# A change to a kernel

A Trainium2 kernel in Tile. Each change is traced through the code before it is run; then its result is given, and at the end why.

## The inputs

From the reference program:

~~~python
D_MODEL = 2048
BATCH = 1
SEQ = 256
DEPTH = 1
D_CONV = D_MODEL // 2
CONV_WIDTH = 3
N_HEADS = 16
N_KV_HEADS = 4
HEAD_DIM = 64
D_ATTN = N_HEADS * HEAD_DIM
D_KV = N_KV_HEADS * HEAD_DIM
WINDOW = 128
BLOCK = 128
ROPE_THETA = 10000.0
N_BRANCH = 2
D_FF = 5632
EPS = 1e-6
SPLIT_SIZES = (D_CONV, D_CONV, D_CONV, D_ATTN, D_KV, D_KV, D_MODEL, D_MODEL)
SPLIT_POINTS = tuple(int(p) for p in np.cumsum(SPLIT_SIZES)[:-1])
D_IN_PROJ = int(sum(SPLIT_SIZES))
kernel_name = "hybrid_gated_shortconv_swa_convffn"
_drawn_inputs = setup_inputs
def setup_inputs(seed: int = 0) -> dict:
    key = jax.random.key(seed)
    ks = jax.random.split(key, 16)
    f32 = jnp.float32
    def nrm(k, shape, fan_in):
        return jax.random.normal(k, shape, f32) * (fan_in ** -0.5)
    x = jax.random.normal(ks[0], (BATCH, SEQ, D_MODEL), f32)
    return {
        "x": x,
        "norm_mix_g": 1.0 + 0.02 * jax.random.normal(ks[1], (DEPTH, D_MODEL), f32),
        "w_in": nrm(ks[2], (DEPTH, D_MODEL, D_IN_PROJ), D_MODEL),
        "b_gate": 0.02 * jax.random.normal(ks[3], (DEPTH, N_BRANCH * D_MODEL), f32),
        "conv_a_w": nrm(ks[4], (DEPTH, CONV_WIDTH, D_CONV), CONV_WIDTH),
        "w_out_a": nrm(ks[5], (DEPTH, D_CONV, D_MODEL), D_CONV),
        "sink_logits": 0.5 * jax.random.normal(ks[6], (DEPTH, N_HEADS), f32),
        "w_o_attn": nrm(ks[7], (DEPTH, D_ATTN, D_MODEL), D_ATTN),
        "w_mix_out": nrm(ks[8], (DEPTH, D_MODEL, D_MODEL), D_MODEL),
        "norm_ffn_g": 1.0 + 0.02 * jax.random.normal(ks[9], (DEPTH, D_MODEL), f32),
        "ffn_w_up": nrm(ks[10], (DEPTH, D_MODEL, 2 * D_FF), D_MODEL),
        "ffn_conv_w": nrm(ks[11], (DEPTH, CONV_WIDTH, 2 * D_FF), CONV_WIDTH),
        "ffn_conv_b": 0.02 * jax.random.normal(ks[12], (DEPTH, 2 * D_FF), f32),
        "ffn_w_down": nrm(ks[13], (DEPTH, D_FF, D_MODEL), D_FF),
        "norm_final_g": 1.0 + 0.02 * jax.random.normal(ks[14], (D_MODEL,), f32),
    }
def setup_inputs(seed=0):
    import zlib
    import numpy as np
    out = dict(_drawn_inputs(seed))
    spreads = {}
    factors = {'norm_mix_g': 2.88,
     'b_gate': 8.0,
     'sink_logits': 64.0,
     'norm_ffn_g': 12.908,
     'ffn_conv_b': 13.439,
     'norm_final_g': 7.759}
    for name, (base, spread) in spreads.items():
        noise = np.random.default_rng([zlib.crc32(name.encode()), seed]).standard_normal(out[name].shape)
        drawn = base * np.exp(spread * noise) if base else spread * noise
        out[name] = __import__('jax').numpy.asarray(drawn.astype(out[name].dtype))
    for name, factor in factors.items():
        out[name] = (out[name] * factor).astype(out[name].dtype)
    return out
~~~

## The kernel

This version passes the check below. Lines that stand in the diff are not repeated here, as marked.

~~~python
from contextlib import ExitStack
import concourse.bass as bass
import concourse.tile as tile
from concourse import mybir
from concourse._compat import with_exitstack
F32 = mybir.dt.float32
F32R = mybir.dt.float32r
AF = mybir.ActivationFunctionType
ALU = mybir.AluOpType
AX = mybir.AxisListType
PSUM = bass.MemoryType.PSUM
P = 128
D = 2048
T = 256
KT = D // P
D_CONV = 1024
HEADS = 16
HD = 64
D_FF = 5632
FT = D_FF // P
EPS = 1e-6
WINDOW = 128
THETA = 10000.0
CH = 8
V_GMIX = 0
V_GFFN = V_GMIX + KT
V_GFIN = V_GFFN + KT
V_BGATE = V_GFIN + KT
V_CONVA = V_BGATE + 2 * KT
V_FCW = V_CONVA + 3 * 8
V_FCB = V_FCW + 3 * 2 * FT
V_SINK = V_FCB + 2 * FT
V_END = V_SINK + HEADS
# ... lines 34 to 45 stand in the diff
    lin = ctx.enter_context(tc.tile_pool(name="lin", bufs=4, space=PSUM))
    aps = ctx.enter_context(tc.tile_pool(name="aps", bufs=1, space=PSUM))
    x = cpool.tile([P, KT, T], F32, tag="x", name="x")
# ... lines 49 to 370 stand in the diff
    inv = np.float32(THETA) ** (-np.arange(half, dtype=np.float32) / np.float32(half))
    ang = (np.arange(T, dtype=np.float32)[:, None] * inv[None, :]).astype(np.float32).astype(np.float64)
    p = np.arange(P)
    c = np.zeros((P, C_END), np.float32)
# ... lines 375 to 383 stand in the diff
    import numpy as np
    def tiles(w):
        k, n = w.shape
        return np.ascontiguousarray(w.reshape(k // P, P, n // P, P).transpose(2, 1, 0, 3))
    def cols(v):
        return v.reshape(-1, P).T
    w = a["w_in"][0]
    cv, dc = 3 * D_CONV, D_CONV
    q0, k0, v0, g0 = cv, cv + 1024, cv + 1280, cv + 1536
    heads = [h for pair in PAIRS for h in pair]
    order = list(range(k0, k0 + 256)) + list(range(v0, v0 + 256))
    for h in heads:
        order += range(q0 + HD * h, q0 + HD * (h + 1))
    for j in range(8):
        for base in (dc, 2 * dc, 0):
            order += range(base + P * j, base + P * (j + 1))
    order += range(g0, g0 + 2 * D)
    up = []
    for i in range(FT):
        up += list(range(P * i, P * (i + 1))) + list(range(D_FF + P * i, D_FF + P * (i + 1)))
    att = [HD * h + d for h in heads for d in range(HD)]
    f32 = np.float32
    vec = np.concatenate(
        [
            cols(a["norm_mix_g"][0]),
            cols(a["norm_ffn_g"][0]),
            cols(a["norm_final_g"]),
            cols(a["b_gate"][0]),
            cols(a["conv_a_w"][0]),
            cols(a["ffn_conv_w"][0]),
            cols(a["ffn_conv_b"][0]),
            np.broadcast_to(a["sink_logits"][0], (P, HEADS)),
        ],
        axis=1,
    )
    return {
        "xT": np.ascontiguousarray(a["x"][0].T.reshape(KT, P, T).transpose(1, 0, 2)),
        "w_in": tiles(w[:, order]),
        "w_oa": tiles(a["w_out_a"][0]),
        "w_o": tiles(a["w_o_attn"][0][att, :]),
        "w_mix": tiles(a["w_mix_out"][0]),
        "w_up": tiles(a["ffn_w_up"][0][:, up]),
        "w_dn": tiles(a["ffn_w_down"][0]),
        "vec": np.ascontiguousarray(vec),
        "cst": _constants(),
    }
def kernel(**inputs):
    import numpy as _np
    import concourse.bacc as _bacc
    import concourse.tile as _tile
    from concourse.bass_utils import run_bass_kernel_spmd as _run
    nc = _bacc.Bacc("TRN2", target_bir_lowering=False, num_devices=1)
    arrays, args = {}, []
    for name, a in _layout({k: _np.asarray(v) for k, v in inputs.items()}).items():
        arrays[f"in_{name}_dram"] = a
        args.append(nc.dram_tensor(f"in_{name}_dram", a.shape, F32, kind="ExternalInput").ap())
    args.append(nc.dram_tensor("out_0_dram", (P, KT, T), F32, kind="ExternalOutput").ap())
    with _tile.TileContext(nc) as tc:
        hybrid_block_kernel(tc, *args)
    r = _run(nc, [arrays], core_ids=[0])
    o = r.results[0]["out_0_dram"]
    return _np.ascontiguousarray(o.transpose(2, 1, 0)).reshape(1, T, D)
~~~

## The check

Each version is built for the chip and then run in the instruction-level simulator with its race detector on. The run must end, and the outputs must be finite and agree with the reference within bounds. A version can fail by a data race, a semaphore race, a deadlock, NaN or inf, wrong values, a read of memory that it has not written, or a refusal by the build. The simulator fills memory that was never written with NaN and refuses most reads of bytes that still belong to an earlier tile. Tile gives a tile its slot at its first write; tiles of one tag take their slots in the order in which the code first writes them, while other ready work may be reordered; a deadlock over slots is found when the kernel is built. The race detector takes semaphore waits and drains, with what follows from them, as order. Queue order serves between TensorE's matmuls and transposes, except in the row-tile case below; on another engine it does not order a compute instruction's write after an earlier compute instruction's read, whatever the distance. It also counts as data races, when nothing orders them, two engines on one PSUM bank and 32-partition quadrant, reads included; two matmuls from different row tiles of one tiling mode into one bank and quadrant; and two Pool instructions in which different Q7 cores both read or both write the same 16 partitions, the cores being counted from each operand's start partition. A wait on an engine's compute instruction covers its earlier compute instructions. Most reads of SBUF or PSUM bytes last written under another tensor's name are refused, padding included.

## Change 1, to the kernel above

~~~diff
--- before.py
+++ after.py
@@ -34,12 +34,13 @@
 C_COS = 0
 C_SIN = C_COS + T
 C_MASK = C_SIN + T
-C_ID = C_MASK + 2 * T
+C_ID = C_MASK + T
 C_END = C_ID + P
 PAIRS = [(t, 4 + t) for t in range(4)] + [(8 + t, 12 + t) for t in range(4)]
 @with_exitstack
 def hybrid_block_kernel(ctx: ExitStack, tc: tile.TileContext, xT, w_in, w_oa, w_o, w_mix, w_up, w_dn, vec, cst, out):
     nc = tc.nc
+    ctx.enter_context(tc.manual_schedule())
     cpool = ctx.enter_context(tc.tile_pool(name="cpool", bufs=1))
     wpool = ctx.enter_context(tc.tile_pool(name="wpool", bufs=4))
     spool = ctx.enter_context(tc.tile_pool(name="spool", bufs=2))
@@ -49,322 +50,429 @@
     vt = cpool.tile([P, V_END], F32, tag="vt", name="vt")
     ct = cpool.tile([P, C_END], F32, tag="ct", name="ct")
     ones = cpool.tile([P, P], F32, tag="ones", name="ones")
-    nc.vector.memset(ones, 1.0 / D)
+    eps = cpool.tile([P, 1], F32, tag="eps", name="eps")
+    nsink = cpool.tile([P, HEADS], F32, tag="nsink", name="nsink")
     ident = ct[:, C_ID : C_ID + P]
-    nc.sync.dma_start(vt, vec)
     def col(i):
         return vt[:, i : i + 1]
-    def load(src, n):
-        raw = wpool.tile([P, CH, P], F32, tag="raw", name="raw")
-        nc.sync.dma_start(raw[:, :n, :], src)
-        hi = wpool.tile([P, CH, P], F32R, tag="whi", name="whi")
-        lo = wpool.tile([P, CH, P], F32R, tag="wlo", name="wlo")
-        nc.scalar.copy(hi[:, :n, :], raw[:, :n, :])
-        nc.vector.tensor_tensor(lo[:, :n, :], raw[:, :n, :], hi[:, :n, :], op=ALU.subtract)
-        return hi, lo
+    due, active = [], []
+    now, count = [0], [0]
+    def at(n, fn):
+        due.append((n, count[0], fn))
+        count[0] += 1
+    def later(n, fn):
+        at(now[0] + n, fn)
+    def begin(fn, *args):
+        g = fn(*args)
+        if hasattr(g, "send") and next(g, 0) != 0:
+            active.append(g)
+    def step():
+        for g in list(active):
+            if next(g, 0) == 0:
+                active.remove(g)
+    def finish():
+        while active:
+            step()
+    def run_due():
+        step()
+        while True:
+            ready = sorted(d for d in due if d[0] <= now[0])
+            if not ready:
+                return
+            due.remove(ready[0])
+            begin(ready[0][2])
+    FETCH, HI, LO = 5, 3, 2
+    def run(groups):
+        chunks = []
+        for size, jobs, pre in groups:
+            n = jobs[0][1]
+            for k0 in range(0, n, size):
+                for i, job in enumerate(jobs):
+                    chunks.append((job, k0, min(size, n - k0), pre if i == 0 else None))
+        raws, his, los, banks = {}, {}, {}, {}
+        def fetch(c):
+            (w, *_), k0, kn, pre = chunks[c]
+            if pre is not None:
+                pre(0, k0, kn)
+            raws[c] = wpool.tile([P, CH, P], F32, tag="raw", name="raw")
+            nc.sync.dma_start(raws[c][:, :kn, :], w[:, k0 : k0 + kn, :])
+        def high(c):
+            _, k0, kn, pre = chunks[c]
+            if pre is not None:
+                pre(1, k0, kn)
+            his[c] = wpool.tile([P, CH, P], F32R, tag="whi", name="whi")
+            nc.scalar.copy(his[c][:, :kn, :], raws[c][:, :kn, :])
+        def low(c):
+            _, k0, kn, pre = chunks[c]
+            if pre is not None:
+                pre(2, k0, kn)
+            los[c] = wpool.tile([P, CH, P], F32R, tag="wlo", name="wlo")
+            nc.vector.tensor_tensor(los[c][:, :kn, :], raws.pop(c)[:, :kn, :], his[c][:, :kn, :], op=ALU.subtract)
+        nxt = 0
+        for c, (job, k0, kn, _) in enumerate(chunks):
+            while nxt <= c + FETCH:
+                for fn, i in ((fetch, nxt), (high, nxt - FETCH + HI), (low, nxt - FETCH + LO)):
+                    if 0 <= i < len(chunks):
+                        fn(i)
+                nxt += 1
+            _, n, rhs, epi = job
+            if k0 == 0:
+                banks[id(job)] = lin.tile([P, 2 * T], F32, tag="ps", name="ps")
+            ps = banks[id(job)]
+            hi, lo = his.pop(c), los.pop(c)
+            for k in range(k0, k0 + kn):
+                a, i, last = rhs(k), k - k0, k == n - 1
+                if not last:
+                    nc.tensor.matmul(ps, hi[:, i, :], a, start=k == 0, stop=False)
+                nc.tensor.matmul(ps[:, 0:T], lo[:, i, :], a[:, 0:T], start=False, stop=False)
+                if last:
+                    nc.tensor.matmul(ps, hi[:, i, :], a, start=False, stop=True)
+            now[0] += 1
+            run_due()
+            if k0 + kn == n:
+                begin(epi, banks.pop(id(job)))
+        finish()
     def split(dst, src):
         nc.scalar.copy(dst[:, 0:T], src)
+        yield 1
         nc.vector.tensor_tensor(dst[:, T : 2 * T], src, dst[:, 0:T], op=ALU.subtract)
-    jobs = []
-    LOOK = 3
-    state = {"chunks": [], "next": 0}
-    def run(jobs):
-        chunks = []
-        for j, (src, n, rhs, epi) in enumerate(jobs):
-            for k0 in range(0, n, CH):
-                chunks.append((j, k0, min(CH, n - k0)))
-        loaded = {}
-        nxt = 0
-        ps = None
-        for c, (j, k0, kn) in enumerate(chunks):
-            while nxt < len(chunks) and nxt <= c + LOOK:
-                jj, kk, nn = chunks[nxt]
-                loaded[nxt] = load(jobs[jj][0][:, kk : kk + nn, :], nn)
-                nxt += 1
-            src, n, rhs, epi = jobs[j]
-            if k0 == 0:
-                ps = lin.tile([P, 2 * T], F32, tag="ps", name="ps")
-            hi, lo = loaded.pop(c)
-            for k in range(k0, k0 + kn):
-                a = rhs(k)
-                i = k - k0
-                if k < n - 1:
-                    nc.tensor.matmul(ps, hi[:, i, :], a, start=k == 0, stop=False)
-                    nc.tensor.matmul(ps[:, 0:T], lo[:, i, :], a[:, 0:T], start=False, stop=False)
-                else:
-                    nc.tensor.matmul(ps[:, 0:T], lo[:, i, :], a[:, 0:T], start=False, stop=False)
-                    nc.tensor.matmul(ps, hi[:, i, :], a, start=False, stop=True)
-            if k0 + kn == n:
-                epi(ps)
-    def total(ps, name="tot"):
+    def gsplit_hi(dst, src, g):
+        nc.scalar.mul(dst[:, 0:T], src, g)
+    def gsplit_lo(dst, src, g):
+        nc.vector.scalar_tensor_tensor(dst[:, T : 2 * T], src, g, dst[:, 0:T], op0=ALU.mult, op1=ALU.subtract)
+    def total(ps, dst=None):
         b = spool.tile([P, T], F32, tag="evb", name="evb")
         nc.scalar.copy(b, ps[:, T : 2 * T])
-        t = spool.tile([P, T], F32, tag="evt", name=name)
-        nc.vector.tensor_tensor(t, ps[:, 0:T], b, op=ALU.add)
-        return t
-    def inv_rms(acc, name):
+        yield 1
+        if dst is None:
+            dst = spool.tile([P, T], F32, tag="evt", name="evt")
+        nc.vector.tensor_tensor(dst, ps[:, 0:T], b, op=ALU.add)
+        return dst
+    def inv_rms(parts, name):
         ps = aps.tile([P, 2 * T], F32, tag="tp", name="nps")
-        nc.tensor.matmul(ps[:, 0:T], ones, acc, start=True, stop=True)
-        v = spool.tile([P, T], F32, tag="evb", name="nv")
+        for i, a in enumerate(parts):
+            nc.tensor.matmul(ps[:, 0:T], ones, a, start=i == 0, stop=i == len(parts) - 1)
+        ln = spool.tile([P, T], F32, tag="evb", name="ln")
+        nc.scalar.activation(ln, ps[:, 0:T], AF.Ln, bias=eps)
+        v = spool.tile([P, T], F32, tag="evt", name="nv")
         nc.vector.tensor_scalar(v, ps[:, 0:T], EPS, None, op0=ALU.add)
-        s = spool.tile([P, T], F32, tag="evt", name="ns")
-        nc.scalar.activation(s, v, AF.Sqrt)
-        r0 = spool.tile([P, T], F32, tag="sq", name="nr")
-        nc.vector.reciprocal(r0, s)
-        t = spool.tile([P, T], F32, tag="evt", name="nt")
+        r0 = spool.tile([P, T], F32, tag="sq", name="r0")
+        nc.scalar.activation(r0, ln, AF.Exp, scale=-0.5)
+        t = spool.tile([P, T], F32, tag="evs", name="nt")
         nc.vector.tensor_tensor(t, r0, r0, op=ALU.mult)
-        nc.vector.tensor_tensor(t, t, v, op=ALU.mult)
-        nc.vector.tensor_scalar(t, t, -0.5, 1.5, op0=ALU.mult, op1=ALU.add)
+        nc.vector.scalar_tensor_tensor(t, t, -0.5, v, op0=ALU.mult, op1=ALU.mult)
         r = cpool.tile([P, T], F32, tag="r", name=name)
-        nc.vector.tensor_tensor(r, r0, t, op=ALU.mult)
+        nc.vector.scalar_tensor_tensor(r, t, 1.5, r0, op0=ALU.add, op1=ALU.mult)
         return r
     def conv3(dst, src, w0, w1, w2, bias):
         if bias is None:
-            nc.vector.tensor_scalar(dst, src, w1, None, op0=ALU.mult)
+            nc.scalar.mul(dst, src, w1)
         else:
             nc.scalar.activation(dst, src, AF.Identity, bias=bias, scale=w1)
+        yield 1
         nc.vector.scalar_tensor_tensor(dst[:, 1:T], src[:, 0 : T - 1], w0, dst[:, 1:T], op0=ALU.mult, op1=ALU.add)
         nc.vector.scalar_tensor_tensor(
             dst[:, 0 : T - 1], src[:, 1:T], w2, dst[:, 0 : T - 1], op0=ALU.mult, op1=ALU.add
         )
-    xs = cpool.tile([P, KT, 2 * T], F32R, tag="A", name="xs")
-    acc1 = spool.tile([P, T], F32, tag="acc", name="acc1", bufs=1)
-    def gsplit(dst, src, g):
-        nc.scalar.mul(dst[:, 0:T], src, g)
-        nc.vector.scalar_tensor_tensor(dst[:, T : 2 * T], src, g, dst[:, 0:T], op0=ALU.mult, op1=ALU.subtract)
-    for c in range(4):
-        nc.scalar.dma_start(x[:, 4 * c : 4 * c + 4, :], xT[:, 4 * c : 4 * c + 4, :])
-    nc.scalar.dma_start(ct, cst)
-    def norm_x():
-        for k in range(KT):
-            gsplit(xs[:, k, :], x[:, k, :], col(V_GMIX + k))
     def sumsq(k, src, acc):
-        sq = spool.tile([P, T], F32, tag="sq", name="sq")
-        nc.gpsimd.tensor_tensor(sq if k else acc, src, src, op=ALU.mult)
+        sq = spool.tile([P, T], F32, tag="sq", name="sq") if k else acc
+        nc.gpsimd.tensor_tensor(sq, src, src, op=ALU.mult)
         if k:
             nc.gpsimd.tensor_tensor(acc, acc, sq, op=ALU.add)
-    norm_x()
-    for k in range(KT):
-        sumsq(k, x[:, k, :], acc1)
-    B = cpool.tile([P, 2 * 8, 2 * T], F32R, tag="B", name="ya_att")
-    yin, att = B[:, 0:8, :], B[:, 8:16, :]
-    ms = None
-    with tc.tile_pool(name="p1", bufs=1) as p1:
-        gates = p1.tile([P, 2 * KT, T], F32, tag="gates", name="gates")
-        qk = p1.tile([P, 10, T], F32, tag="qk", name="qk")
-        vtok = p1.tile([P, 2, T], F32, tag="vtok", name="vtok")
-        rr = {}
-        def r1():
-            if "r" not in rr:
-                rr["r"] = inv_rms(acc1, "r1")
-            return rr["r"]
-        def scaled(ps, dst=None):
-            t = total(ps)
-            if dst is None:
-                dst = spool.tile([P, T], F32, tag="evs", name="evs")
-            nc.vector.tensor_tensor(dst, t, r1(), op=ALU.mult)
-            return dst
-        def epi_qk(i):
-            def f(ps):
-                scaled(ps, qk[:, i, :])
-                if i == 1:
-                    rope(0, 2)
-                elif i > 1 and i % 4 == 1:
-                    rope(i - 3, i + 1)
-            return f
-        def rope(a, b):
-            rot = p1.tile([P, 4, T], F32, tag="rot", name="rot")
-            for s, d in ((32, 0), (0, 32), (96, 64), (64, 96)):
-                nc.gpsimd.dma_start(rot[d : d + 32, 0 : b - a, :], qk[s : s + 32, a:b, :])
-            for i in range(a, b):
-                nc.gpsimd.tensor_tensor(rot[:, i - a, :], rot[:, i - a, :], ct[:, C_SIN : C_SIN + T], op=ALU.mult)
-                nc.gpsimd.tensor_tensor(qk[:, i, :], qk[:, i, :], ct[:, C_COS : C_COS + T], op=ALU.mult)
-                nc.gpsimd.tensor_tensor(qk[:, i, :], qk[:, i, :], rot[:, i - a, :], op=ALU.add)
-        def epi_v(i):
-            def f(ps):
-                v = scaled(ps)
-                tp = aps.tile([P, 2, T], F32, tag="tp", name="vtp")
-                for b in range(2):
-                    nc.tensor.transpose(tp[:, b, 0:P], v[:, b * P : (b + 1) * P], ident)
-                nc.vector.tensor_copy(vtok[:, :, i * P : (i + 1) * P], tp[:, :, 0:P])
-            return f
-        probs = {}
-        def att_scores(t):
-            kv = t // 4
-            sc = [aps.tile([P, 2, T], F32, tag=f"s{e}", name=f"s{e}") for e in range(2)]
+    nc.scalar.dma_start(vt[:, 0:V_BGATE], vec[:, 0:V_BGATE])
+    nc.vector.memset(ones, 1.0 / D)
+    nc.vector.memset(eps, EPS)
+    nc.scalar.preload_act_table_set("natural_log_exp_and_others")
+    xs = cpool.tile([P, KT, 2 * T], F32R, tag="A", name="xs")
+    sq1 = cpool.tile([P, KT, T], F32, tag="B", name="sq1")
+    def pre_x(stage, k0, kn):
+        if stage == 0 and k0 == 0:
+            for a, b in ((0, 2), (2, 4), (4, 8), (8, 12), (12, 16)):
+                if a == 8:
+                    nc.sync.dma_start(vt[:, V_BGATE:], vec[:, V_BGATE:])
+                nc.sync.dma_start(x[:, a:b, :], xT[:, a:b, :])
+            nc.sync.dma_start(ct, cst)
+        for k in range(k0, k0 + kn):
+            if stage == 1:
+                gsplit_hi(xs[:, k, :], x[:, k, :], col(V_GMIX + k))
+            elif stage == 2:
+                gsplit_lo(xs[:, k, :], x[:, k, :], col(V_GMIX + k))
+        if stage == 2:
+            nc.scalar.square(sq1[:, k0 : k0 + kn, :], x[:, k0 : k0 + kn, :])
+            if k0:
+                nc.gpsimd.tensor_tensor(sq1[:, 0:4, :], sq1[:, 0:4, :], sq1[:, k0 : k0 + kn, :], op=ALU.add)
+    rr = {}
+    def r1():
+        nc.gpsimd.tensor_tensor(sq1[:, 0:2, :], sq1[:, 0:2, :], sq1[:, 2:4, :], op=ALU.add)
+        rr["r"] = inv_rms([sq1[:, 0, :], sq1[:, 1, :]], "r1")
+        nc.vector.tensor_scalar(nsink, vt[:, V_SINK : V_SINK + HEADS], -1.0, None, op0=ALU.mult)
+    p0 = ctx.enter_context(ExitStack())
+    box = {}
+    def scaled(ps, dst=None):
+        t = yield from total(ps)
+        if dst is None:
+            dst = spool.tile([P, T], F32, tag="evs", name="evs")
+        nc.vector.tensor_tensor(dst, t, rr["r"], op=ALU.mult)
+        return dst
+    p1 = p0.enter_context(tc.tile_pool(name="p1", bufs=1))
+    qs = p1.tile([P, 8, 2, T], F32R, tag="qs", name="qs")
+    kh = p1.tile([P, 2, 2, T], F32R, tag="kh", name="kh")
+    kl = p1.tile([P, 2, 2, T], F32R, tag="kl", name="kl")
+    vtok = p1.tile([P, 2, T], F32, tag="vtok", name="vtok")
+    def rope(raw):
+        rot = p1.tile([P, 2, T], F32, tag="rot", name="rot")
+        for s, d in ((32, 0), (0, 32), (96, 64), (64, 96)):
+            nc.gpsimd.dma_start(rot[d : d + 32], raw[s : s + 32])
+        for i in range(2):
+            nc.gpsimd.tensor_tensor(raw[:, i, :], raw[:, i, :], ct[:, C_COS : C_COS + T], op=ALU.mult)
+            nc.gpsimd.tensor_tensor(rot[:, i, :], rot[:, i, :], ct[:, C_SIN : C_SIN + T], op=ALU.mult)
+            nc.gpsimd.tensor_tensor(raw[:, i, :], raw[:, i, :], rot[:, i, :], op=ALU.add)
+    def move(dst, src):
+        nc.gpsimd.dma_start(dst.bitcast(F32), src.bitcast(F32))
+    def rope_k(raw):
+        rope(raw)
+        for _ in range(3):
+            yield 1
+        for e in range(2):
+            nc.scalar.copy(kh[:, :, e, :], raw)
+        yield 1
+        for e in range(2):
+            nc.vector.tensor_tensor(kl[:, :, e, :], raw, kh[:, :, e, :], op=ALU.subtract)
+        for a in (kh, kl):
+            move(a[64:128, :, 0, :], a[0:64, :, 0, :])
+            move(a[0:64, :, 1, :], a[64:128, :, 1, :])
+    def rope_q(raw, t):
+        rope(raw)
+        for _ in range(3):
+            yield 1
+        for e in range(2):
+            nc.scalar.copy(qs[:, t : t + 2, e, :], raw)
+        yield 1
+        lo = p1.tile([P, 2, T], F32R, tag="qlo", name="qlo")
+        nc.vector.tensor_tensor(lo, raw, qs[:, t : t + 2, 0, :], op=ALU.subtract)
+        move(qs[64:128, t : t + 2, 0, :], lo[0:64])
+        move(qs[0:64, t : t + 2, 1, :], lo[64:128])
+    def epi_qk(i, ps):
+        if i % 2 == 0:
+            box["qk"] = p1.tile([P, 2, T], F32, tag="qkraw", name="qkraw", bufs=2)
+        raw = box["qk"]
+        yield from scaled(ps, raw[:, i % 2, :])
+        if i == 1:
+            yield from rope_k(raw)
+        elif i % 2 == 1:
+            yield from rope_q(raw, i - 3)
+    def epi_v(i, ps):
+        v = p1.tile([P, T], F32, tag="vraw", name="vraw", bufs=2)
+        yield from scaled(ps, v)
+        yield 1
+        tp = aps.tile([P, 2, T], F32, tag="tp", name="vtp")
+        for b in range(2):
+            nc.tensor.transpose(tp[:, b, 0:P], v[:, b * P : (b + 1) * P], ident)
+        yield 1
+        nc.scalar.copy(vtok[:, :, i * P : (i + 1) * P], tp[:, :, 0:P])
+    probs = {}
+    mask = ct[:, C_MASK : C_MASK + T]
+    def att_scores(t, e):
+        kv = t // 4
+        sc = aps.tile([P, 2, T], F32, tag=f"s{e}", name=f"s{e}")
+        for n in range(2):
+            q = qs[:, t, e, n * P : (n + 1) * P]
+            nc.tensor.matmul(sc[:, n, :], q, kh[:, kv, e, :], start=True, stop=False)
+            nc.tensor.matmul(sc[:, n, :], q, kl[:, kv, e, :], start=False, stop=True)
+        h = PAIRS[t][e]
+        sink, ns = col(V_SINK + h), nsink[:, h : h + 1]
+        flat = sc.rearrange("p n t -> p (n t)")
+        nc.vector.tensor_tensor(flat[:, P : 3 * P], flat[:, P : 3 * P], mask, op=ALU.add)
+        st = p1.tile([P, 8], F32, tag="st", name="st", bufs=4)
+        mx, nm, den, es = (st[:, 2 * i : 2 * i + 2] for i in range(4))
+        nc.vector.tensor_reduce(mx, sc, axis=AX.X, op=ALU.max, negate=True)
+        nc.vector.tensor_scalar(nm, mx, HD**-0.5, ns, op0=ALU.mult, op1=ALU.min)
+        yield 1
+        p = p1.tile([P, 2, T], F32, tag="p", name="p", bufs=3)
+        for n in range(2):
+            nc.scalar.activation(
+                p[:, n, :], sc[:, n, :], AF.Exp, bias=nm[:, n : n + 1], scale=HD**-0.5, accum_out=den[:, n : n + 1]
+            )
+        nc.scalar.activation(es, nm, AF.Exp, bias=sink)
+        yield 1
+        nc.vector.tensor_tensor(den, den, es, op=ALU.add)
+        nc.vector.reciprocal(den, den)
+        for n in range(2):
+            nc.vector.tensor_scalar(p[:, n, :], p[:, n, :], den[:, n : n + 1], None, op0=ALU.mult)
+        probs[t, e] = p
+    def att_turn(t, e):
+        p = probs.pop((t, e))
+        tp = aps.tile([P, 2, T], F32, tag="tp", name="ptp")
+        for b in range(2):
             for n in range(2):
-                for e in range(2):
-                    h = slice(64 * e, 64 * e + 64)
-                    nc.tensor.matmul(
-                        sc[e][:, n, :], qk[h, 2 + t, n * P : (n + 1) * P], qk[h, kv, :], start=True, stop=True
-                    )
+                nc.tensor.transpose(tp[:, b, n * P : (n + 1) * P], p[:, n, b * P : (b + 1) * P], ident)
+        yield 1
+        pT = p1.tile([P, 2, T], F32, tag="pT", name="pT", bufs=2)
+        nc.scalar.copy(pT, tp)
+        probs[t, e] = pT
+    def att_out(t):
+        kv = t // 4
+        o = aps.tile([P, 2 * T], F32, tag="av", name="av")
+        pT = [probs.pop((t, e)) for e in range(2)]
+        for b in range(2):
             for e in range(2):
-                sink = col(V_SINK + PAIRS[t][e])
-                p = p1.tile([P, 2, T], F32, tag="p", name="p", bufs=3)
-                probs[t, e] = p
-                msk = ct[:, C_MASK : C_MASK + 2 * T].rearrange("p (n t) -> p n t", n=2)
-                nc.vector.scalar_tensor_tensor(p, sc[e], HD**-0.5, msk, op0=ALU.mult, op1=ALU.add)
-                st = p1.tile([P, 8], F32, tag="st", name="st", bufs=4)
-                mx, nm, den, es = (st[:, 2 * i : 2 * i + 2] for i in range(4))
-                nc.vector.tensor_reduce(mx, p, axis=AX.X, op=ALU.max)
-                nc.vector.tensor_scalar(nm, mx, sink, -1.0, op0=ALU.max, op1=ALU.mult)
-                for n in range(2):
-                    nc.scalar.activation(
-                        p[:, n, :], p[:, n, :], AF.Exp, bias=nm[:, n : n + 1], accum_out=den[:, n : n + 1]
-                    )
-                nc.scalar.activation(es, nm, AF.Exp, bias=sink)
-                nc.vector.tensor_tensor(den, den, es, op=ALU.add)
-                nc.vector.reciprocal(den, den)
-                for n in range(2):
-                    nc.vector.tensor_scalar(p[:, n, :], p[:, n, :], den[:, n : n + 1], None, op0=ALU.mult)
-        def att_out(t):
-            kv = t // 4
-            o = aps.tile([P, 2 * T], F32, tag="av", name="av")
-            for e in range(2):
-                p = probs.pop((t, e))
-                tp = aps.tile([P, 2, T], F32, tag="tp", name="ptp")
-                for b in range(2):
-                    for n in range(2):
-                        nc.tensor.transpose(tp[:, b, n * P : (n + 1) * P], p[:, n, b * P : (b + 1) * P], ident)
-                pT = p1.tile([P, 2, T], F32, tag="pT", name="pT", bufs=2)
-                nc.scalar.copy(pT, tp)
                 v0 = 128 * kv + 64 * e
-                for b in range(2):
-                    nc.tensor.matmul(
-                        o[64 * e : 64 * e + 64, 0:T], vtok[:, b, v0 : v0 + HD], pT[:, b, :], start=b == 0, stop=b == 1
-                    )
-            split(att[:, t, :], o[:, 0:T])
-        tasks = []
-        for t in range(9):
-            if t < 8:
-                tasks.append(lambda t=t: att_scores(t))
-            if t > 0:
-                tasks.append(lambda t=t: att_out(t - 1))
-        conv = {}
-        def epi_conv(j, what):
-            def f(ps):
-                z = p1.tile([P, T], F32, tag="cvz", name=f"cv{what}", bufs=4)
-                scaled(ps, z)
-                conv[what] = z
-                if what == "v":
-                    u = conv["c"]
-                    nc.vector.tensor_tensor(u, u, z, op=ALU.mult)
-                    y = p1.tile([P, T], F32, tag="cvz", name="cvy", bufs=4)
-                    conv3(y, u, col(V_CONVA + j), col(V_CONVA + 8 + j), col(V_CONVA + 16 + j), None)
-                    conv["y"] = y
-                elif what == "b":
-                    y = conv["y"]
-                    nc.vector.tensor_tensor(y, y, z, op=ALU.mult)
-                    split(yin[:, j, :], y)
-                if tasks:
-                    tasks.pop(0)()
-            return f
-        def epi_gate(i):
-            def f(ps):
-                z = scaled(ps)
-                nc.scalar.activation(gates[:, i, :], z, AF.Sigmoid, bias=col(V_BGATE + i))
-                if tasks:
-                    tasks.pop(0)()
-            return f
-        def epi_ya(m):
-            def f(ps):
-                t = total(ps)
-                nc.vector.tensor_tensor(gates[:, m, :], gates[:, m, :], t, op=ALU.mult)
-            return f
-        xr = lambda k: xs[:, k, :]
-        m = 0
-        for i in range(2):
-            jobs.append((w_in[m], KT, xr, epi_qk(i)))
-            m += 1
-        for i in range(2):
-            jobs.append((w_in[m], KT, xr, epi_v(i)))
-            m += 1
-        for i in range(8):
-            jobs.append((w_in[m], KT, xr, epi_qk(2 + i)))
-            m += 1
-        for j in range(8):
-            for what in "cvb":
-                jobs.append((w_in[m], KT, xr, epi_conv(j, what)))
-                m += 1
-        for i in range(2 * KT):
-            jobs.append((w_in[m], KT, xr, epi_gate(i)))
-            m += 1
-        for m in range(KT):
-            jobs.append((w_oa[m], 8, lambda k: yin[:, k, :], epi_ya(m)))
-        box = {}
-        def merged():
-            if "m" not in box:
-                box["m"] = cpool.tile([P, KT, 2 * T], F32R, tag="A", name="ms")
-            return box["m"]
-        def hsplit():
-            if "h" not in box:
-                box["h"] = cpool.tile([P, KT, 2 * T], F32R, tag="B", name="hs")
-            return box["h"]
-        def epi_yb(m):
-            def f(ps):
-                t = total(ps)
-                nc.vector.tensor_tensor(t, t, gates[:, KT + m, :], op=ALU.mult)
-                nc.vector.tensor_tensor(t, t, gates[:, m, :], op=ALU.add)
-                split(merged()[:, m, :], t)
-            return f
-        acc2 = spool.tile([P, T], F32, tag="acc", name="acc2", bufs=1)
-        def epi_mix(m):
-            def f(ps):
-                t = total(ps)
-                nc.vector.tensor_tensor(x[:, m, :], x[:, m, :], t, op=ALU.add)
-                gsplit(hsplit()[:, m, :], x[:, m, :], col(V_GFFN + m))
-                sumsq(m, x[:, m, :], acc2)
-            return f
-        for m in range(KT):
-            jobs.append((w_o[m], 8, lambda k: att[:, k, :], epi_yb(m)))
-        for m in range(KT):
-            jobs.append((w_mix[m], KT, lambda k: merged()[:, k, :], epi_mix(m)))
-        run(jobs)
-    with tc.tile_pool(name="p2", bufs=1) as p2:
+                nc.tensor.matmul(
+                    o[64 * e : 64 * e + 64, 0:T], vtok[:, b, v0 : v0 + HD], pT[e][:, b, :], start=b == 0, stop=b == 1
+                )
+        yield 1
+        yield from split(box["B"][:, 8 + t, :], o[:, 0:T])
+    conv = {}
+    def epi_conv(j, what, ps):
+        z = p1.tile([P, T], F32, tag="cvz", name=f"cv{what}", bufs=4)
+        conv[what] = z
+        yield from scaled(ps, z)
+        if what == "v":
+            u = conv["c"]
+            nc.vector.tensor_tensor(u, u, z, op=ALU.mult)
+            yield 1
+            y = p1.tile([P, T], F32, tag="cvz", name="cvy", bufs=4)
+            conv["y"] = y
+            yield from conv3(y, u, col(V_CONVA + j), col(V_CONVA + 8 + j), col(V_CONVA + 16 + j), None)
+        elif what == "b":
+            y = conv["y"]
+            nc.vector.tensor_tensor(y, y, z, op=ALU.mult)
+            yield 1
+            yield from split(box["B"][:, j, :], y)
+    xr = lambda k: xs[:, k, :]
+    def start_b():
+        box["B"] = cpool.tile([P, 16, 2 * T], F32R, tag="B", name="ya_att")
+    first = []
+    for i in range(2):
+        first.append((w_in[i], KT, xr, lambda ps, i=i: at(13, lambda: epi_qk(i, ps))))
+    first.append((w_in[2], KT, xr, lambda ps: at(13, lambda: epi_v(0, ps))))
+    at(13, r1)
+    groups = [(4, first, pre_x)]
+    def single(w, n, rhs, epi, size=CH):
+        return (size, [(w, n, rhs, epi)], None)
+    groups.append(single(w_in[3], KT, xr, lambda ps: epi_v(1, ps)))
+    for i in range(8):
+        groups.append(single(w_in[4 + i], KT, xr, lambda ps, i=i: epi_qk(2 + i, ps)))
+    for j in range(8):
+        for w, what in enumerate("cvb"):
+            groups.append(single(w_in[12 + 3 * j + w], KT, xr, lambda ps, j=j, what=what: epi_conv(j, what, ps)))
+    at(14, start_b)
+    for t in range(8):
+        for n, fn in (
+            (0, lambda t=t: att_scores(t, 0)),
+            (3, lambda t=t: att_scores(t, 1)),
+            (5, lambda t=t: att_turn(t, 0)),
+            (8, lambda t=t: att_turn(t, 1)),
+            (10, lambda t=t: att_out(t)),
+        ):
+            at(26 + 11 * t // 2 + n, fn)
+    def lazy(key, make):
+        if key not in box:
+            box[key] = make()
+        return box[key]
+    def start_gates():
+        p0.close()
+        p1b = p0.enter_context(tc.tile_pool(name="p1b", bufs=1))
+        return p1b.tile([P, 2 * KT, T], F32, tag="gates", name="gates")
+    def epi_gate(i, ps):
+        z = yield from scaled(ps)
+        yield 1
+        gates = lazy("gates", start_gates)
+        nc.scalar.activation(gates[:, i, :], z, AF.Sigmoid, bias=col(V_BGATE + i))
+    def epi_ya(m, ps):
+        t = yield from total(ps)
+        gates = box["gates"]
+        nc.vector.tensor_tensor(gates[:, m, :], gates[:, m, :], t, op=ALU.mult)
+    merged = lambda: lazy("m", lambda: cpool.tile([P, KT, 2 * T], F32R, tag="A", name="ms"))
+    hsplit = lambda: lazy("h", lambda: cpool.tile([P, KT, 2 * T], F32R, tag="B", name="hs"))
+    def epi_yb(m, ps):
+        gates = box["gates"]
+        t = yield from total(ps)
+        nc.vector.tensor_tensor(t, t, gates[:, KT + m, :], op=ALU.mult)
+        nc.vector.tensor_tensor(t, t, gates[:, m, :], op=ALU.add)
+        yield 1
+        yield from split(merged()[:, m, :], t)
+    acc2 = spool.tile([P, T], F32, tag="acc", name="acc2", bufs=1)
+    def epi_mix(m, ps):
+        t = yield from total(ps)
+        nc.vector.tensor_tensor(x[:, m, :], x[:, m, :], t, op=ALU.add)
+        yield 1
+        gsplit_hi(hsplit()[:, m, :], x[:, m, :], col(V_GFFN + m))
+        sumsq(m, x[:, m, :], acc2)
+        if m == KT - 1:
+            later(3, r2)
+        yield 1
+        gsplit_lo(hsplit()[:, m, :], x[:, m, :], col(V_GFFN + m))
+    for i in range(2 * KT):
+        groups.append(single(w_in[36 + i], KT, xr, lambda ps, i=i: epi_gate(i, ps)))
+    for m in range(KT):
+        groups.append(single(w_oa[m], 8, lambda k: box["B"][:, k, :], lambda ps, m=m: epi_ya(m, ps)))
+    for m in range(KT):
+        groups.append(single(w_o[m], 8, lambda k: box["B"][:, 8 + k, :], lambda ps, m=m: epi_yb(m, ps)))
+    def outer_first(jobs, n):
+        groups.append((4, jobs[:n], None))
+        groups.extend((CH, [job], None) for job in jobs[n:])
+    outer_first([(w_mix[m], KT, lambda k: merged()[:, k, :], lambda ps, m=m: epi_mix(m, ps)) for m in range(KT)], 3)
+    def start_ffn():
+        p0.close()
+        box["p2"] = p0.enter_context(tc.tile_pool(name="p2", bufs=1))
         actA = cpool.tile([P, KT, 2 * T], F32R, tag="A", name="actA")
-        actC = p2.tile([P, FT - KT, 2 * T], F32R, tag="actC", name="actC")
-        act = lambda k: actA[:, k, :] if k < KT else actC[:, k - KT, :]
-        rr2 = {}
-        half = {}
-        def epi_up(i, which):
-            c = i + which * FT
-            def f(ps):
-                if "r" not in rr2:
-                    rr2["r"] = inv_rms(acc2, "r2")
-                t = total(ps)
-                nc.vector.tensor_tensor(t, t, rr2["r"], op=ALU.mult)
-                y = p2.tile([P, T], F32, tag=f"up{which}", name=f"up{which}", bufs=2)
-                conv3(y, t, col(V_FCW + c), col(V_FCW + 2 * FT + c), col(V_FCW + 4 * FT + c), col(V_FCB + c))
-                if which == 0:
-                    s = p2.tile([P, T], F32, tag="sg", name="sg", bufs=2)
-                    nc.scalar.activation(s, y, AF.Sigmoid)
-                    nc.vector.tensor_tensor(s, s, y, op=ALU.mult)
-                    half["a"] = s
-                else:
-                    s = half["a"]
-                    nc.vector.tensor_tensor(s, s, y, op=ALU.mult)
-                    split(act(i), s)
-            return f
-        acc3 = spool.tile([P, T], F32, tag="acc", name="acc3", bufs=1)
-        def epi_dn(m):
-            def f(ps):
-                t = total(ps)
-                nc.vector.tensor_tensor(x[:, m, :], x[:, m, :], t, op=ALU.add)
-                sumsq(m, x[:, m, :], acc3)
-            return f
-        hs = box["h"]
-        jobs2 = []
-        for i in range(FT):
-            for which in range(2):
-                jobs2.append((w_up[2 * i + which], KT, lambda k: hs[:, k, :], epi_up(i, which)))
-        for m in range(KT):
-            jobs2.append((w_dn[m], FT, act, epi_dn(m)))
-        run(jobs2)
-        r3 = inv_rms(acc3, "r3")
-        for m in range(KT):
-            nc.vector.scalar_tensor_tensor(x[:, m, :], x[:, m, :], col(V_GFIN + m), r3, op0=ALU.mult, op1=ALU.mult)
-            if m % 4 == 3:
-                nc.sync.dma_start(out[:, m - 3 : m + 1, :], x[:, m - 3 : m + 1, :])
+        actC = box["p2"].tile([P, FT - KT, 2 * T], F32R, tag="actC", name="actC")
+        return actA, actC
+    def act(k):
+        actA, actC = box["act"]
+        return actA[:, k, :] if k < KT else actC[:, k - KT, :]
+    half = {}
+    def r2():
+        rr["r"] = inv_rms([acc2], "r2")
+    def epi_up(i, which, ps):
+        c = i + which * FT
+        t = yield from scaled(ps)
+        yield 1
+        lazy("act", start_ffn)
+        p2 = box["p2"]
+        y = p2.tile([P, T], F32, tag=f"up{which}", name=f"up{which}", bufs=2)
+        yield from conv3(y, t, col(V_FCW + c), col(V_FCW + 2 * FT + c), col(V_FCW + 4 * FT + c), col(V_FCB + c))
+        if which == 0:
+            yield 1
+            s = p2.tile([P, T], F32, tag="sg", name="sg", bufs=2)
+            half[i] = s
+            nc.scalar.activation(s, y, AF.Sigmoid)
+            yield 1
+            nc.vector.tensor_tensor(s, s, y, op=ALU.mult)
+        else:
+            s = half.pop(i)
+            nc.vector.tensor_tensor(s, s, y, op=ALU.mult)
+            yield 1
+            yield from split(act(i), s)
+    def epi_dn(m, ps):
+        t = yield from total(ps)
+        if m == 0:
+            box["acc3"] = spool.tile([P, T], F32, tag="acc", name="acc3", bufs=1)
+            nc.scalar.preload_act_table_set("natural_log_exp_and_others")
+        acc3 = box["acc3"]
+        h = x[:, m, :]
+        nc.vector.tensor_tensor(h, h, t, op=ALU.add)
+        if m < KT - 1:
+            sumsq(m, h, acc3)
+        else:
+            sq = spool.tile([P, T], F32, tag="sq", name="sq")
+            nc.scalar.square(sq, h)
+            rr["r"] = inv_rms([acc3, sq], "r3")
+        nc.scalar.mul(h, h, col(V_GFIN + m))
+    jobs = []
+    for i in range(FT):
+        for which in range(2):
+            epi = lambda ps, i=i, which=which: epi_up(i, which, ps)
+            jobs.append((w_up[2 * i + which], KT, lambda k: hsplit()[:, k, :], epi))
+    outer_first(jobs, 3)
+    outer_first([(w_dn[m], FT, act, lambda ps, m=m: epi_dn(m, ps)) for m in range(KT)], 2)
+    run(groups)
+    assert not due, due
+    for m in range(KT):
+        nc.vector.tensor_tensor(x[:, m, :], x[:, m, :], rr["r"], op=ALU.mult)
+        if m % 2 == 1:
+            (nc.sync if m % 4 == 1 else nc.scalar).dma_start(out[:, m - 1 : m + 1, :], x[:, m - 1 : m + 1, :])
 def _constants():
     import numpy as np
     half = HD // 2
@@ -375,9 +483,9 @@
     c[:, C_COS : C_COS + T] = np.cos(ang).T[p % half]
     sign = np.where(p % HD < half, -1.0, 1.0)[:, None]
     c[:, C_SIN : C_SIN + T] = sign * np.sin(ang).T[p % half]
-    q = np.arange(T).reshape(2, P).T[:, :, None]
-    k = np.arange(T)[None, None, :]
-    c[:, C_MASK : C_MASK + 2 * T] = np.where(np.abs(q - k) <= WINDOW, 0.0, -1e30).reshape(P, 2 * T)
+    q, k = p[:, None], np.arange(P)[None, :]
+    c[:, C_MASK : C_MASK + P] = np.where(k + P - q <= WINDOW, 0.0, -1e30)
+    c[:, C_MASK + P : C_MASK + T] = np.where(q + P - k <= WINDOW, 0.0, -1e30)
     c[:, C_ID : C_ID + P] = np.eye(P)
     return c
 def _layout(a):
~~~

### Trace

1. Hunks in order.
- Constants: `C_ID = C_MASK + T`. The mask shrinks to 256 columns and `ct` to 896.
- Context: `tc.manual_schedule()` is entered.
- Setup: `eps` and `nsink` are new in cpool. `load` and the old `run` are replaced by generators, a clock `now` and a `due` list.
- `run`: tags raw, whi and wlo (4 slots each) and `ps` (4 banks), with staged fetch, high and low.
- `inv_rms`: Ln and Exp, then a Newton step; tags tp, evb, evt, sq, evs, r.
- `sq1` takes tag B before `ya_att`. p1 gains qs, kh, kl, qlo, qkraw and vraw.
- Attention is split into scores, turn and out, with tags s0, s1, tp, av, p, pT, st.
- Conv, gates, ya, yb, mix, up and dn become generators. p1, p1b and p2 are opened through `p0`.
- `_constants`: two 128-column masks.

2. Weight slots. At trip `nxt`, the code issues fetch(nxt), high(nxt-2), low(nxt-3). For c=0, nxt runs 0..5, giving high 0..3 and low 0..2 before matmul 0. fetch(4) reuses raw 0, whose last reader low(0) was issued at nxt=3. In the middle, c=20 issues fetch 25, high 23, low 22. raw 21 was read by low(21) a trip earlier, whi slot 19 and wlo slot 18 are free of later matmuls. At the end, `0 <= i < len(chunks)` cuts the tail. No slot needs a later matmul.

3. First group. Three jobs of 16 k-tiles in size 4 make 12 chunks. `pre` goes with chunks 0, 3, 6, 9. gsplit_hi comes at high, gsplit_lo at low, both before the chunk's matmul. Squares fill sq1 0:4, then 4:8, 8:12 and 12:16 are added into 0:4. low(9) is issued at c=7, before `at(13, r1)`. r1 folds 2:4 into 0:2 and sums two parts through `ones`. All of sq1 that is read was written. `vt` below V_BGATE is loaded first, the rest before `ct`, so sinks are present for nsink.

4. Norm: r0 = exp(-0.5 ln(v)); t = r0²·(-0.5)·v; r = (t+1.5)·r0. This is the Newton form of before. The Trainium skill's ScalarE page gives exp errors of up to 165 ULP measured; the step squares that relative error away. PSUM is read by ScalarE and VectorE, which Tile orders per bank.

5. Clock 13. Due order is r1 (count 0), epi_qk(0), epi_qk(1), epi_v(0). Each of the last three issues `nc.scalar.copy(b, ps[:, T : 2 * T])` with b in evb, two slots. ln is evb 1, then b's are 2, 3, 4. Does tile 4 need a read that comes later? Yes: tile 2's reader is the vector add at clock 14. On the queues, ScalarE waits at copy 4. VectorE has before that add only low(15), which needs high(15), issued at c=12 ahead of copy 4. Its add reads b 2, written ahead of copy 4. So VectorE passes and frees the slot; high(16) merely waits. There is no cycle per engine. If manual scheduling demanded one global order it would be a cycle; the printed lines do not show that, so some doubt stays.

6. Banks at the same point. Jobs 0..2 hold three banks and w_in[3] takes the fourth at chunks 13, 14. w_in[4] first writes at c=14, after the clock-14 step read bank 0. Closed. aps has tp, s0, s1, av: 4+4 banks.

7. QK. epi_qk(0) and (1) share `box["qk"]`. rope_k runs at 14, copies at 17, kl and moves at 18. qkraw's third tile is first written at 21, after 18. rope_q for i=3 starts at 19, hi at 22, lo and moves at 23; scores t=0 come at 26. i=9 finishes at 35, used at 59. vtp is transposed at 15 and copied at 16, before epi_v(1)'s transposes at 16, since active order puts v(0) first.

8. Score values. qs e=0 holds q hi in partitions 0-63 and its lo in 64-127; kh e=0 holds k hi in both halves. The first matmul gives (qh+ql)·kh, the second (qh+ql)·kl. For e=1 the halves swap. `move` bitcasts both sides to F32, so no DMA cast is asked.

9. Mask and softmax. flat 128:256 is q 0..127, key k+128: `k + P - q <= WINDOW`. flat 256:384 is q+128, key k: `q + P - k`. The other two blocks differ by at most 127. With negate, nm = min(-max·s, -sink), so every exponent is at most 0, also for sinks scaled by 64. Masked entries become about -1.25e29 and give 0.

10. Attention tiles. Bases are 26, 31, 37, 42, ..., 64. p(0,0) is written at 27, read at 31; p(1,1), the fourth, is written at 35. pT(0,0) at 32, pT(0,1) at 35, out at 36, pT(1,0) at 37 reusing the first. tp turns at 31, 34, 36, 39 are each evacuated one clock later. The last out is at 74.

11. av: e=0 writes partitions 0-63 and e=1 64-127. By the Trainium skill's PSUM page, groups in different quadrants are independent, so the interleaved starts are sound.

12. Conv. With c begun at s, v multiplies u at s+3, y is written by ScalarE at s+4, its taps at s+5 before b's multiply, and b's split ends at s+7 before the next c writes. Four cvz slots suffice.

13. p1 closing. The last conv epilogue begins at 78 and ends its subtract at 81. Gate 0 begins at 80 and calls `start_gates` at 82. No p1 access follows.

14. Gates to mix. ms column 15 is issued three clocks after yb(15) begins; mix reads columns 12..15 only from its tenth chunk. hs column 15 likewise, against up's tenth chunk. r2 is due at mix(15)+5, before the first scaled at +11.

15. Up pair i=0, begun at +10 and +11. At +14, up0 sets `half[i]` and issues sigmoid; up1 then pops it and multiplies by y1. At +15, up0 multiplies by y0, and up1 copies afterwards. Is the split taken before y0? No: `active` keeps up0 first, and the products commute. The third evs tile is written at +13 after up0's taps read the first.

16. Down. act(43) ends five clocks after its last epilogue begins; k0=40 is the 21st chunk. acc3 holds m=0..14 and `sq` holds 15. x is scaled by g only after the square, and by r3 in the final loop. All due entries have run.

17. Space, fullest with p2: cpool 16384+1888+3584+512+4+64+65536+1024 = 88996. wpool 49152, spool 9216, p2 57344+4096+2048 = 63488. Total 210852, under about 212,800. The old sum was 211808, so even padding eps and nsink to 128 bytes fits. With p1 (51328) the total is 198692.

18. Weighing. No value, range or slot fault was found. The riskiest new access is the evb copy at clock 13, closed by VectorE's add not standing behind anything that waits for it. The remaining risk is a deadlock report there. The forecast is a pass.

Verdict before the run: it passes the check (chance of passing: 74 in 100).

### Result

The version passed the check.

## Why change 1 passed

A near version read memory that it had not written, or went out of bounds:

~~~text
RuntimeError: Attempt to read data for sbuf tensor ms_4835 (id: 818) accessed memory that's potentially conflicting with
  - xs_82 (line 186, id: 12)
~~~

From that version to this one (the hunks that bear on the fault; 4 others are left out):

~~~diff
--- before.py
+++ after.py
@@ -401,22 +400,27 @@
         gsplit_hi(hsplit()[:, m, :], x[:, m, :], col(V_GFFN + m))
         sumsq(m, x[:, m, :], acc2)
+        if m == KT - 1:
+            later(3, r2)
         yield 1
         gsplit_lo(hsplit()[:, m, :], x[:, m, :], col(V_GFFN + m))
-    groups = []
     for i in range(2 * KT):
         groups.append(single(w_in[36 + i], KT, xr, lambda ps, i=i: epi_gate(i, ps)))
     for m in range(KT):
-        groups.append(single(w_oa[m], 8, lambda k: B[:, k, :], lambda ps, m=m: epi_ya(m, ps)))
+        groups.append(single(w_oa[m], 8, lambda k: box["B"][:, k, :], lambda ps, m=m: epi_ya(m, ps)))
     for m in range(KT):
-        groups.append(single(w_o[m], 8, lambda k: B[:, 8 + k, :], lambda ps, m=m: epi_yb(m, ps)))
-    for m in range(KT):
-        groups.append(single(w_mix[m], KT, lambda k: merged()[:, k, :], lambda ps, m=m: epi_mix(m, ps)))
-    run(groups)
-    p0.close()
-    p2 = p0.enter_context(tc.tile_pool(name="p2", bufs=1))
-    actA = cpool.tile([P, KT, 2 * T], F32R, tag="A", name="actA")
-    actC = p2.tile([P, FT - KT, 2 * T], F32R, tag="actC", name="actC")
-    act = lambda k: actA[:, k, :] if k < KT else actC[:, k - KT, :]
-    hs = box["h"]
+        groups.append(single(w_o[m], 8, lambda k: box["B"][:, 8 + k, :], lambda ps, m=m: epi_yb(m, ps)))
+    def outer_first(jobs, n):
+        groups.append((4, jobs[:n], None))
+        groups.extend((CH, [job], None) for job in jobs[n:])
+    outer_first([(w_mix[m], KT, lambda k: merged()[:, k, :], lambda ps, m=m: epi_mix(m, ps)) for m in range(KT)], 3)
+    def start_ffn():
+        p0.close()
+        box["p2"] = p0.enter_context(tc.tile_pool(name="p2", bufs=1))
+        actA = cpool.tile([P, KT, 2 * T], F32R, tag="A", name="actA")
+        actC = box["p2"].tile([P, FT - KT, 2 * T], F32R, tag="actC", name="actC")
+        return actA, actC
+    def act(k):
+        actA, actC = box["act"]
+        return actA[:, k, :] if k < KT else actC[:, k - KT, :]
     half = {}
     def r2():
~~~

The near version's fault lies at the handover from `epi_yb` to `w_mix`. The code decides it: a matmul must be issued after the writes of the `ms` columns that it reads. `epi_yb` issues the high half of its column two clocks after it begins and the low half at three, and each `step()` comes after that chunk's matmuls.

The near version ran each `w_mix` job alone in chunks of `CH`, 8 columns. Its second chunk read columns 8..15, while column 15 was not written at all and the low half of column 14 was still due. `ms` takes tag A after `xs`, so the read met bytes last owned by `xs`. The message names that pair; these columns are the likely ones, since it gives no column.

Here `outer_first([(w_mix[m], KT, ...` with 3 jobs in chunks of 4 goes round three jobs per block of columns. Columns 12..15 are first read in the tenth chunk, well after the third clock.

The merged run also drops the `finish()` before the up and down projections. The same ordering covers them: `hs` column 15 is complete three clocks after `epi_mix(15)` begins, against the tenth chunk, and `act(43)` five clocks after its epilogue begins, against the 21st.

On a chip. No chip run of this version is shown, and a pass in the simulator leaves that open.

The trace in hindsight. The forecast was right. Steps 14 and 16 decided it by counting last writes against the chunks that read them, though step 18 ranked the clock-13 `evb` copy as riskier.

Step 6 is false in "w_in[3] takes the fourth at chunks 13, 14": the first group fills chunks 0..11, so `w_in[3]` is chunks 12 and 13. Its `c=14` for `w_in[4]` is right, and the bank argument stands.

The space sums in step 17 recount exactly, but its old sum of 211808 is the one with p2; the old p1 was larger, 63616 bytes, so the old peak was 211936. Step 5 left open whether manual scheduling would see a cycle over the `evb` slots; that rested on builder behaviour not printed, and the pass settles that this build finds none.

To carry over. When separate runs are merged and a drain such as `finish()` disappears, count for each handover the clock at which the last column's final half is issued against the chunk that first reads it. Chunk size and job interleaving set that distance.
